# Matmul issue order inside the shared split-precision GEMM helper (`chunks` / `use`)

A Trainium2 kernel in Tile, reviewed for correctness before it was run.

## The reference

~~~python
import math
import jax, jax.numpy as jnp
from jax import lax
import numpy as np
D_MODEL = 2048
BATCH = 1
SEQ = 256
DEPTH = 1
N_META = 16
Q_BLOCK = 128
HEAD_DIM = 128
FOX_HEADS = 6
FOX_W = FOX_HEADS * HEAD_DIM
DIFF_HEADS = 4
DIFF_QK = 64
DIFF_V = 128
DIFF_W = DIFF_HEADS * DIFF_V
CONV_CH = 768
CONV_WIDTH = 31
MIX_W = FOX_W + DIFF_W + CONV_CH
D_FF = 5632
FFN_CONV = 3
EPS = 1e-6
SUBLN_EPS = 1e-5
FOX_SCALE = HEAD_DIM ** -0.5
DIFF_SCALE = DIFF_QK ** -0.5
O_FQ = 0
O_FK = O_FQ + FOX_W
O_FV = O_FK + FOX_W
O_FF = O_FV + FOX_W
O_DQ = O_FF + FOX_HEADS
O_DK = O_DQ + DIFF_HEADS * 2 * DIFF_QK
O_DV = O_DK + DIFF_HEADS * 2 * DIFF_QK
O_CG = O_DV + DIFF_W
N_IN = O_CG + 2 * CONV_CH
def rmsnorm(x, g, eps=EPS):
    xf = x.astype(jnp.float32)
    y = xf * lax.rsqrt(jnp.mean(xf * xf, axis=-1, keepdims=True) + eps)
    return (y * g.astype(jnp.float32)).astype(x.dtype)
def layernorm(x, g, b):
    xf = x.astype(jnp.float32)
    mu = jnp.mean(xf, axis=-1, keepdims=True)
    xc = xf - mu
    y = xc * lax.rsqrt(jnp.mean(xc * xc, axis=-1, keepdims=True) + EPS)
    return (y * g.astype(jnp.float32) + b.astype(jnp.float32)).astype(x.dtype)
def causal_dwconv(x, w):
    k = w.shape[0]
    return lax.conv_general_dilated(
        x, w[:, None, :].astype(x.dtype), window_strides=(1,), padding=[(k - 1, 0)],
        dimension_numbers=("NWC", "WIO", "NWC"), feature_group_count=x.shape[-1])
def query_blocks(length):
    return [(0, N_META)] + [(s, min(s + Q_BLOCK, length)) for s in range(N_META, length, Q_BLOCK)]
def causal_mask(start, end):
    return jnp.arange(end)[None, :] <= jnp.arange(start, end)[:, None]
def fox_attention(q, k, v, log_f):
    c = jnp.transpose(jnp.cumsum(log_f, axis=1), (0, 2, 1))
    outs = []
    for start, end in query_blocks(q.shape[1]):
        s = jnp.einsum("bqhd,bkhd->bhqk", q[:, start:end], k[:, :end],
                       preferred_element_type=jnp.float32) * FOX_SCALE
        s = s + c[:, :, start:end, None] - c[:, :, None, :end]
        s = jnp.where(causal_mask(start, end), s, -jnp.inf)
        p = jax.nn.softmax(s, axis=-1)
        outs.append(jnp.einsum("bhqk,bkhd->bqhd", p.astype(v.dtype), v[:, :end]))
    return jnp.concatenate(outs, axis=1)
def diff_attention(q1, q2, k1, k2, v, lam):
    outs = []
    for start, end in query_blocks(q1.shape[1]):
        mask = causal_mask(start, end)
        s1 = jnp.einsum("bqhd,bkhd->bhqk", q1[:, start:end], k1[:, :end],
                        preferred_element_type=jnp.float32) * DIFF_SCALE
        s2 = jnp.einsum("bqhd,bkhd->bhqk", q2[:, start:end], k2[:, :end],
                        preferred_element_type=jnp.float32) * DIFF_SCALE
        p1 = jax.nn.softmax(jnp.where(mask, s1, -jnp.inf), axis=-1)
        p2 = jax.nn.softmax(jnp.where(mask, s2, -jnp.inf), axis=-1)
        p = p1 - lam * p2
        outs.append(jnp.einsum("bhqk,bkhd->bqhd", p.astype(v.dtype), v[:, :end]))
    return jnp.concatenate(outs, axis=1)
def hybrid_mixer(h, layer, w_in, b_f, lam_q1, lam_k1, lam_q2, lam_k2, g_sub,
                 w_dw, b_dw, ln_g, ln_b, w_out):
    bsz, length, _ = h.shape
    proj = h @ w_in
    fq = proj[..., O_FQ:O_FK].reshape(bsz, length, FOX_HEADS, HEAD_DIM)
    fk = proj[..., O_FK:O_FV].reshape(bsz, length, FOX_HEADS, HEAD_DIM)
    fv = proj[..., O_FV:O_FF].reshape(bsz, length, FOX_HEADS, HEAD_DIM)
    log_f = jax.nn.log_sigmoid((proj[..., O_FF:O_DQ] + b_f).astype(jnp.float32))
    y_fox = fox_attention(fq, fk, fv, log_f).reshape(bsz, length, FOX_W)
    dq = proj[..., O_DQ:O_DK].reshape(bsz, length, DIFF_HEADS, 2, DIFF_QK)
    dk = proj[..., O_DK:O_DV].reshape(bsz, length, DIFF_HEADS, 2, DIFF_QK)
    dv = proj[..., O_DV:O_CG].reshape(bsz, length, DIFF_HEADS, DIFF_V)
    lam_init = 0.8 - 0.6 * math.exp(-0.3 * layer)
    lam = (jnp.exp(jnp.sum(lam_q1.astype(jnp.float32) * lam_k1.astype(jnp.float32)))
           - jnp.exp(jnp.sum(lam_q2.astype(jnp.float32) * lam_k2.astype(jnp.float32)))
           + lam_init)
    y_diff = diff_attention(dq[..., 0, :], dq[..., 1, :], dk[..., 0, :], dk[..., 1, :], dv, lam)
    y_diff = (rmsnorm(y_diff, g_sub, SUBLN_EPS) * (1.0 - lam_init)).reshape(bsz, length, DIFF_W)
    a = proj[..., O_CG:O_CG + CONV_CH]
    gt = proj[..., O_CG + CONV_CH:N_IN]
    u = a * jax.nn.sigmoid(gt)
    u = causal_dwconv(u, w_dw) + b_dw
    y_conv = jax.nn.silu(layernorm(u, ln_g, ln_b))
    y = jnp.concatenate([y_fox, y_diff, y_conv], axis=-1)
    return y @ w_out
def conv_gated_ffn(h, w_gate, w_up, w_conv, w_down):
    g = causal_dwconv(h @ w_gate, w_conv)
    return (jax.nn.silu(g) * (h @ w_up)) @ w_down
def first_inputs(seed: int = 0) -> dict:
    key = jax.random.key(seed)
    ks = jax.random.split(key, 24)
    f32 = jnp.float32
    def nrm(k, shape, scale):
        return jax.random.normal(k, shape, f32) * scale
    def gain(k, shape):
        return 1.0 + 0.05 * jax.random.normal(k, shape, f32)
    return {
        "x": nrm(ks[0], (BATCH, SEQ, D_MODEL), 1.0),
        "meta_tokens": nrm(ks[1], (N_META, D_MODEL), 1.0),
        "w_in": nrm(ks[2], (DEPTH, D_MODEL, N_IN), D_MODEL ** -0.5),
        "b_f": nrm(ks[3], (DEPTH, FOX_HEADS), 0.1),
        "lam_q1": nrm(ks[4], (DEPTH, DIFF_QK), 0.1),
        "lam_k1": nrm(ks[5], (DEPTH, DIFF_QK), 0.1),
        "lam_q2": nrm(ks[6], (DEPTH, DIFF_QK), 0.1),
        "lam_k2": nrm(ks[7], (DEPTH, DIFF_QK), 0.1),
        "g_sub": gain(ks[8], (DEPTH, DIFF_V)),
        "w_dw": nrm(ks[9], (DEPTH, CONV_WIDTH, CONV_CH), CONV_WIDTH ** -0.5),
        "b_dw": nrm(ks[10], (DEPTH, CONV_CH), 0.02),
        "ln_g": gain(ks[11], (DEPTH, CONV_CH)),
        "ln_b": nrm(ks[12], (DEPTH, CONV_CH), 0.02),
        "w_out": nrm(ks[13], (DEPTH, MIX_W, D_MODEL), MIX_W ** -0.5),
        "w_gate": nrm(ks[14], (DEPTH, D_MODEL, D_FF), D_MODEL ** -0.5),
        "w_up": nrm(ks[15], (DEPTH, D_MODEL, D_FF), D_MODEL ** -0.5),
        "w_ffn_conv": nrm(ks[16], (DEPTH, FFN_CONV, D_FF), FFN_CONV ** -0.5),
        "w_down": nrm(ks[17], (DEPTH, D_FF, D_MODEL), D_FF ** -0.5),
        "g_pre_mix": gain(ks[18], (DEPTH, D_MODEL)),
        "g_post_mix": gain(ks[19], (DEPTH, D_MODEL)),
        "g_pre_ffn": gain(ks[20], (DEPTH, D_MODEL)),
        "g_post_ffn": gain(ks[21], (DEPTH, D_MODEL)),
    }
def first_block(x, meta_tokens, w_in, b_f, lam_q1, lam_k1, lam_q2, lam_k2, g_sub,
              w_dw, b_dw, ln_g, ln_b, w_out, w_gate, w_up, w_ffn_conv, w_down,
              g_pre_mix, g_post_mix, g_pre_ffn, g_post_ffn):
    bsz = x.shape[0]
    meta = jnp.broadcast_to(meta_tokens.astype(x.dtype)[None], (bsz, N_META, x.shape[-1]))
    h = jnp.concatenate([meta, x], axis=1)
    for layer in range(DEPTH):
        m = hybrid_mixer(rmsnorm(h, g_pre_mix[layer]), layer, w_in[layer], b_f[layer],
                         lam_q1[layer], lam_k1[layer], lam_q2[layer], lam_k2[layer],
                         g_sub[layer], w_dw[layer], b_dw[layer], ln_g[layer], ln_b[layer],
                         w_out[layer])
        h = h + rmsnorm(m, g_post_mix[layer])
        f = conv_gated_ffn(rmsnorm(h, g_pre_ffn[layer]), w_gate[layer], w_up[layer],
                           w_ffn_conv[layer], w_down[layer])
        h = h + rmsnorm(f, g_post_ffn[layer])
    return h[:, N_META:]
ATTN_HEADS = 8
ATTN_WIDTH = ATTN_HEADS * HEAD_DIM
CONV_WIDTH_2 = D_MODEL // 2
CONV_K = 3
MOBA_BLOCK = 256
MOBA_TOP_K = 3
QUERY_CHUNK = 64
D_FF_2 = 4 * D_MODEL
PLE_DIM = 256
RMS_EPS = 1e-6
IN_SIZES = (ATTN_WIDTH, ATTN_WIDTH, ATTN_WIDTH, CONV_WIDTH_2, CONV_WIDTH_2, CONV_WIDTH_2, D_MODEL, D_MODEL)
IN_COLS = sum(IN_SIZES)
def rms_norm(x, g):
    xf = x.astype(jnp.float32)
    y = xf * lax.rsqrt(jnp.mean(xf * xf, axis=-1, keepdims=True) + RMS_EPS)
    return (y * g.astype(jnp.float32)).astype(x.dtype)
def moba_attention(q, k, v):
    B, H, S, hd = q.shape
    dt = q.dtype
    f32 = jnp.float32
    nb = -(-S // MOBA_BLOCK)
    pad = nb * MOBA_BLOCK - S
    kb = jnp.pad(k, ((0, 0), (0, 0), (0, pad), (0, 0))).reshape(B, H, nb, MOBA_BLOCK, hd)
    vb = jnp.pad(v, ((0, 0), (0, 0), (0, pad), (0, 0))).reshape(B, H, nb, MOBA_BLOCK, hd)
    q_blk = jnp.arange(S) // MOBA_BLOCK
    n_sel = min(MOBA_TOP_K, nb - 1)
    scale = HEAD_DIM ** -0.5
    if n_sel > 0:
        k_mean = jnp.mean(kb.astype(f32), axis=3)
        gate = jnp.einsum('bhsd,bhnd->bhsn', q.astype(f32), k_mean)
        past = jnp.arange(nb)[None, :] < q_blk[:, None]
        gate = jnp.where(past[None, None], gate, -jnp.inf)
        _, sel = lax.top_k(gate, n_sel)
        sel_valid = jnp.arange(n_sel)[None, :] < q_blk[:, None]
    bi = jnp.arange(B)[:, None, None, None]
    hi = jnp.arange(H)[None, :, None, None]
    def chunk(c):
        q0 = c * QUERY_CHUNK
        qc = lax.dynamic_slice_in_dim(q, q0, QUERY_CHUNK, axis=2)
        qpos = q0 + jnp.arange(QUERY_CHUNK)
        blk = q0 // MOBA_BLOCK
        k_own = lax.dynamic_index_in_dim(kb, blk, axis=2, keepdims=False)
        v_own = lax.dynamic_index_in_dim(vb, blk, axis=2, keepdims=False)
        kpos = blk * MOBA_BLOCK + jnp.arange(MOBA_BLOCK)
        s_own = jnp.einsum('bhqd,bhkd->bhqk', qc, k_own, preferred_element_type=f32) * scale
        s_own = jnp.where((kpos[None, :] <= qpos[:, None])[None, None], s_own, -jnp.inf)
        if n_sel > 0:
            sel_c = lax.dynamic_slice_in_dim(sel, q0, QUERY_CHUNK, axis=2)
            val_c = lax.dynamic_slice_in_dim(sel_valid, q0, QUERY_CHUNK, axis=0)
            k_sel = kb[bi, hi, sel_c]
            v_sel = vb[bi, hi, sel_c]
            s_sel = jnp.einsum('bhqd,bhqnkd->bhqnk', qc, k_sel, preferred_element_type=f32) * scale
            s_sel = jnp.where(val_c[None, None, :, :, None], s_sel, -jnp.inf)
            s = jnp.concatenate([s_sel.reshape(B, H, QUERY_CHUNK, n_sel * MOBA_BLOCK), s_own], axis=-1)
            probs = jax.nn.softmax(s, axis=-1)
            p_sel = probs[..., :n_sel * MOBA_BLOCK].reshape(B, H, QUERY_CHUNK, n_sel, MOBA_BLOCK)
            p_own = probs[..., n_sel * MOBA_BLOCK:]
            o = (jnp.einsum('bhqnk,bhqnkd->bhqd', p_sel.astype(dt), v_sel, preferred_element_type=f32)
                 + jnp.einsum('bhqk,bhkd->bhqd', p_own.astype(dt), v_own, preferred_element_type=f32))
        else:
            probs = jax.nn.softmax(s_own, axis=-1)
            o = jnp.einsum('bhqk,bhkd->bhqd', probs.astype(dt), v_own, preferred_element_type=f32)
        return o.astype(dt)
    out = lax.map(chunk, jnp.arange(S // QUERY_CHUNK))
    return out.transpose(1, 2, 0, 3, 4).reshape(B, H, S, hd)
def causal_depthwise_conv(u, w):
    C = u.shape[-1]
    return lax.conv_general_dilated(
        u, w[:, None, :].astype(u.dtype), window_strides=(1,), padding=[(CONV_K - 1, 0)],
        dimension_numbers=('NWC', 'WIO', 'NWC'), feature_group_count=C)
def second_inputs(seed: int = 0) -> dict:
    key = jax.random.key(seed)
    ks = jax.random.split(key, 16)
    f32 = jnp.float32
    def nrm(k, shape, scale):
        return jax.random.normal(k, shape, f32) * scale
    def gain(k, shape):
        return 1.0 + 0.05 * jax.random.normal(k, shape, f32)
    return {
        'x': nrm(ks[0], (BATCH, SEQ, D_MODEL), 1.0),
        'p': nrm(ks[1], (DEPTH, BATCH, SEQ, PLE_DIM), 1.0),
        'g_mix': gain(ks[2], (DEPTH, D_MODEL)),
        'w_in': nrm(ks[3], (DEPTH, D_MODEL, IN_COLS), D_MODEL ** -0.5),
        'g_q': gain(ks[4], (DEPTH, HEAD_DIM)),
        'g_k': gain(ks[5], (DEPTH, HEAD_DIM)),
        'w_conv': nrm(ks[6], (DEPTH, CONV_K, CONV_WIDTH_2), CONV_K ** -0.5),
        'w_attn_out': nrm(ks[7], (DEPTH, ATTN_WIDTH, D_MODEL), ATTN_WIDTH ** -0.5),
        'w_conv_out': nrm(ks[8], (DEPTH, CONV_WIDTH_2, D_MODEL), CONV_WIDTH_2 ** -0.5),
        'w_o': nrm(ks[9], (DEPTH, D_MODEL, D_MODEL), D_MODEL ** -0.5),
        'g_mlp': gain(ks[10], (DEPTH, D_MODEL)),
        'w_up': nrm(ks[11], (DEPTH, D_MODEL, D_FF_2), D_MODEL ** -0.5),
        'w_down': nrm(ks[12], (DEPTH, D_FF_2, D_MODEL), D_FF_2 ** -0.5),
        'g_ple': gain(ks[13], (DEPTH, D_MODEL)),
        'w_ple_gate': nrm(ks[14], (DEPTH, D_MODEL, D_MODEL), D_MODEL ** -0.5),
        'w_ple_proj': nrm(ks[15], (DEPTH, PLE_DIM, D_MODEL), PLE_DIM ** -0.5),
    }
def second_block(x, p, g_mix, w_in, g_q, g_k, w_conv, w_attn_out, w_conv_out, w_o,
              g_mlp, w_up, w_down, g_ple, w_ple_gate, w_ple_proj):
    B, S, D = x.shape
    cuts = [int(c) for c in np.cumsum(IN_SIZES)[:-1]]
    r = x
    for i in range(DEPTH):
        h = rms_norm(r, g_mix[i])
        z = h @ w_in[i]
        q, k, v, c_b, c_c, c_x, g_a, g_c = jnp.split(z, cuts, axis=-1)
        q = rms_norm(q.reshape(B, S, ATTN_HEADS, HEAD_DIM), g_q[i]).transpose(0, 2, 1, 3)
        k = rms_norm(k.reshape(B, S, ATTN_HEADS, HEAD_DIM), g_k[i]).transpose(0, 2, 1, 3)
        v = v.reshape(B, S, ATTN_HEADS, HEAD_DIM).transpose(0, 2, 1, 3)
        attn = moba_attention(q, k, v)
        y_attn = attn.transpose(0, 2, 1, 3).reshape(B, S, ATTN_WIDTH) @ w_attn_out[i]
        y_conv = (c_b * causal_depthwise_conv(c_c * c_x, w_conv[i])) @ w_conv_out[i]
        merged = jax.nn.sigmoid(g_a) * y_attn + jax.nn.sigmoid(g_c) * y_conv
        r = r + merged @ w_o[i]
        h = rms_norm(r, g_mlp[i])
        r = r + jnp.square(jax.nn.relu(h @ w_up[i])) @ w_down[i]
        h = rms_norm(r, g_ple[i])
        r = r + jax.nn.sigmoid(h @ w_ple_gate[i]) * (p[i] @ w_ple_proj[i])
    return r
def setup_inputs(seed=0):
    out = dict(first_inputs(seed))
    for name, value in second_inputs(seed + 1).items():
        if name != "x":
            out[name + "_2"] = value
    return out
def reference(
    x, meta_tokens, w_in, b_f, lam_q1, lam_k1, lam_q2, lam_k2, g_sub, w_dw, b_dw, ln_g, ln_b,
    w_out, w_gate, w_up, w_ffn_conv, w_down, g_pre_mix, g_post_mix, g_pre_ffn, g_post_ffn, p_2,
    g_mix_2, w_in_2, g_q_2, g_k_2, w_conv_2, w_attn_out_2, w_conv_out_2, w_o_2, g_mlp_2, w_up_2,
    w_down_2, g_ple_2, w_ple_gate_2, w_ple_proj_2,
):
    x = first_block(
        x, meta_tokens, w_in, b_f, lam_q1, lam_k1, lam_q2, lam_k2, g_sub, w_dw, b_dw, ln_g,
        ln_b, w_out, w_gate, w_up, w_ffn_conv, w_down, g_pre_mix, g_post_mix, g_pre_ffn,
        g_post_ffn,
    )
    return second_block(
        x, p_2, g_mix_2, w_in_2, g_q_2, g_k_2, w_conv_2, w_attn_out_2, w_conv_out_2, w_o_2,
        g_mlp_2, w_up_2, w_down_2, g_ple_2, w_ple_gate_2, w_ple_proj_2,
    )
_drawn_inputs = setup_inputs
def setup_inputs(seed=0):
    import zlib
    import numpy as np
    out = dict(_drawn_inputs(seed))
    spreads = {}
    factors = {'lam_k1': 3.216,
     'lam_q2': 3.403,
     'b_dw': 2.933,
     'ln_b': 5.603,
     'g_q_2': 8.0,
     'g_k_2': 8.0,
     'g_ple_2': 29.093}
    for name, (base, spread) in spreads.items():
        noise = np.random.default_rng([zlib.crc32(name.encode()), seed]).standard_normal(out[name].shape)
        drawn = base * np.exp(spread * noise) if base else spread * noise
        out[name] = __import__('jax').numpy.asarray(drawn.astype(out[name].dtype))
    for name, factor in factors.items():
        out[name] = (out[name] * factor).astype(out[name].dtype)
    return out
~~~

## The kernel before

This version passed the check below.

Parts that the change does not touch are left out, as marked.

~~~python
from collections import deque
from contextlib import ExitStack
import concourse.bass as bass
import concourse.tile as tile
from concourse import mybir
from concourse.masks import make_identity
from concourse._compat import with_exitstack
F32 = mybir.dt.float32
F32R = mybir.dt.float32r
I32 = mybir.dt.int32
AF = mybir.ActivationFunctionType
ALU = mybir.AluOpType
PSUM = bass.MemoryType.PSUM
P = 128
D = 2048
KT = D // P
META = 16
SEQ = 256
T1 = META + SEQ
TQ0 = META - 2
TQ = T1 - TQ0
DFF = 5632
NF = DFF // P
XW = 2 * KT * T1
DFF2 = 8192
NF2 = DFF2 // P
EPS = 1e-6
EPS_SUB = 1e-5
LAM_INIT = 0.8 - 0.6
CW = 31
BIG = 1e30
O_FQ, O_FK, O_FV, O_FF = 0, 768, 1536, 2304
O_DQ, O_DK, O_DV, O_CG = 2310, 2822, 3334, 3846
QB1 = [(TQ0, META - TQ0, META, 256 - TQ0), (META, P, META + P, 256 - META), (META + P, P, T1, P - META)]
KB1 = [(0, META), (META, P), (META + P, P)]
KB2 = [(0, P), (P, P)]
TB_, PT_ = 6, 2
QB2 = [(0, P, P, 256), (P, P, 2 * P, P)]
class Net:
    def __init__(self, ctx, tc):
        self.ctx, self.tc, self.nc = ctx, tc, tc.nc
        pool = lambda name, bufs, **k: ctx.enter_context(tc.tile_pool(name=name, bufs=bufs, **k))
        self.const = pool("const", 1)
        self.hp = pool("hp", 1)
        self.X = pool("X", 3)
        self.dram = pool("dram", 1, space=bass.MemoryType.DRAM)
        self.wst = pool("wst", 3)
        self.whp = pool("whp", 4)
        self.wlp = pool("wlp", 3)
        self.tmp = pool("tmp", 1)
        self.ps = pool("ps", 1, space=PSUM)
        self.mm, self.ax = deque(range(4)), deque(range(4, 8))
        self.units, self.fly, self.vec = deque(), [], deque()
        self.rate = self.rate_v = 1.0
        self.due = self.due_v = 0.0
        self.todo = self.held = None
        self.mark_pe = self.mark_dve = self.mark_act = self.mark_lo = None
        self.guard = ()
        self.uid = 0
    def banks(self, mm):
        while len(self.mm) < mm:
            self.mm.append(self.ax.popleft())
        while len(self.mm) > mm:
            self.ax.append(self.mm.popleft())
    def bank(self, q):
        i = q.popleft()
        q.append(i)
        return self.ps.tile([P, 512], F32, tag=f"b{i}", name=self.nm("ps"))
    def nm(self, s):
        self.uid += 1
        return f"{s}{self.uid}"
    def pairs(self, n, name="x"):
        t = self.X.tile([P, XW], F32R, tag="X", name=self.nm(name))
        return t[:, :2 * KT * n].rearrange("p (k s n) -> p k s n", s=2, n=n)
    def halves(self, name):
        t = self.X.tile([P, XW], F32, tag="X", name=self.nm(name))
        return t[:, :XW // 2], t[:, XW // 2:]
    def t(self, shape, tag, bufs, dt=F32):
        return self.tmp.tile(shape, dt, tag=tag, bufs=bufs, name=self.nm(tag))
    def small(self, n=8, dt=F32):
        return self.t([P, n], "col", 24, dt)
    def aux(self):
        return self.bank(self.ax)
    def tick(self):
        for u in self.fly:
            u.popleft()()
        self.fly = [u for u in self.fly if u]
        self.due += self.rate
        while self.due >= 1:
            self.due -= 1
            if self.units:
                self.begin()
        self.due_v += self.rate_v
        while self.due_v >= 1:
            self.due_v -= 1
            if self.vec:
                with self.behind(self.mark_lo):
                    self.vec.popleft()()
    def begin(self):
        u = deque(self.units.popleft())
        u.popleft()()
        if u:
            self.fly.append(u)
    def add(self, *stages):
        self.units.append(list(stages))
    def now(self, *stages):
        self.fly.append(deque(stages))
    def flush(self):
        self.sync()
        while self.units or self.fly:
            for u in self.fly:
                u.popleft()()
            self.fly = [u for u in self.fly if u]
            if self.units:
                self.begin()
    def flush_vec(self):
        while self.vec:
            self.vec.popleft()()
    def split(self, x, src, scale=None):
        self.split2(x[:, 0], x[:, 1], src, scale)
    def split2(self, hi, lo, src, scale=None):
        nc = self.nc
        if scale is None:
            nc.scalar.activation(hi, src, AF.Copy)
            return nc.vector.tensor_tensor(lo, src, hi.bitcast(F32), ALU.subtract)
        else:
            nc.scalar.activation(hi, src, AF.Copy, scale=scale)
            return nc.vector.scalar_tensor_tensor(lo, src, scale, hi.bitcast(F32), ALU.mult, ALU.subtract)
    def split_w(self, w):
        _, kn, cols = w.shape
        wh = self.whp.tile([P, 1024], F32R, tag="wh", name=self.nm("wh"))
        wl = self.wlp.tile([P, 1024], F32R, tag="wl", name=self.nm("wl"))
        wh = wh[:, :kn * cols].rearrange("p (k n) -> p k n", n=cols)
        wl = wl[:, :kn * cols].rearrange("p (k n) -> p k n", n=cols)
        with ExitStack() as st:
            for g in self.guard:
                st.enter_context(self.tc.issue_after(g.ins))
            self.mark_lo = self.split2(wh, wl, w)
        return wh, wl
    def load(self, W, r0, c, c0, cols):
        w = self.wst.tile([P, 2048], F32, tag="w", name=self.nm("w"))
        w = w[:, :c * cols].rearrange("p (k n) -> p k n", n=cols)
        self.nc.sync.dma_start(w, W[r0 * P:(r0 + c) * P, c0:c0 + cols].rearrange("(k p) n -> p k n", p=P))
        return w
    def gemm(self, *args, **kw):
        for use in self.chunks(*args, **kw):
            self.queue(use)
    def gemms(self, *specs, then=()):
        for uses, f in zip(zip(*[self.chunks(*s, ck=4) for s in specs], strict=True), then, strict=True):
            self.queue(*uses)
            f()
    def behind(self, ins):
        return self.tc.issue_after(ins.ins)
    def scaled(self, f):
        if self.held is None:
            f()
        else:
            self.held.append(f)
    def release(self, n):
        for _ in range(min(n, len(self.held))):
            self.held.pop(0)()
        if self.held:
            self.fly.append(deque([lambda: None, lambda: self.release(n)]))
        else:
            self.held = None
    def queue(self, *uses):
        self.sync()
        self.todo = uses
    def sync(self):
        if self.todo:
            todo, self.todo = self.todo, None
            for use in todo:
                use()
            self.tick()
    def chunks(self, W, c0, nt, rows, xs, n, evac, x0=0, ahead=None, ck=None, merge=True):
        nc = self.nc
        both = merge and 2 * n <= 512
        cols = nt * P
        ck = ck or 2048 // cols
        nk = len(rows)
        ps = []
        def use(parts, done, c):
            if not ps:
                ps.extend(self.bank(self.mm) for _ in range(nt))
            last = done + c == nk
            for k, j in [(k, j) for j in range(nt) for k in range(c)] if last else [(k, j) for k in range(c) for j in range(nt)]:
                wh, wl, i = parts[k]
                kk = done + k
                a = rows[kk][1]
                s = slice(j * P, (j + 1) * P)
                o = ps[j][:, :n]
                st, sp = kk == 0, kk == nk - 1
                xh = xs[:, a, 0, x0:x0 + n]
                if both:
                    o2 = ps[j].rearrange("p (s n) -> p s n", s=2)[:, :, :n]
                    nc.tensor.matmul(o2, wh[:, i, s], xs[:, a, :, x0:x0 + n], start=st, stop=False)
                else:
                    nc.tensor.matmul(o, wh[:, i, s], xh, start=st, stop=False)
                    nc.tensor.matmul(o, wh[:, i, s], xs[:, a, 1, x0:x0 + n], start=False, stop=False)
                nc.tensor.matmul(o, wl[:, i, s], xh, start=False, stop=sp)
                if last and k == c - 1:
                    evac(j, o, ps[j][:, 256:256 + n] if both else None)
        done = 0
        while done < nk:
            c = min(ck, nk - done)
            while rows[done + c - 1][0] - rows[done][0] != c - 1:
                c -= 1
            w = ahead.popleft() if ahead else self.load(W, rows[done][0], c, c0, cols)
            hk = max(1, 1024 // cols)
            parts = []
            for k0 in range(0, c, hk):
                kn = min(hk, c - k0)
                wh, wl = self.split_w(w[:, k0:k0 + kn])
                parts += [(wh, wl, i) for i in range(kn)]
            yield lambda parts=parts, done=done, c=c: use(parts, done, c)
            done += c
    def gemm_rows(self, W, c0, xs, evac):
        ps = []
        def use(parts, done):
            if not ps:
                ps.extend(self.bank(self.mm) for _ in range(2))
            last = done + len(parts) == KT
            n = range(len(parts))
            for i, b in [(i, b) for b in range(2) for i in n] if last else [(i, b) for i in n for b in range(2)]:
                wh, wl, j = parts[i]
                k = done + i
                xh, xl = (xs[:, k, s, b * P:(b + 1) * P] for s in range(2))
                self.nc.tensor.matmul(ps[b], xh, wh[:, j], start=k == 0, stop=False)
                self.nc.tensor.matmul(ps[b], xh, wl[:, j], start=False, stop=False)
                self.nc.tensor.matmul(ps[b], xl, wh[:, j], start=False, stop=k == KT - 1)
                if k == KT - 1:
                    evac(b, ps[b])
        for done in range(0, KT, 4):
            w = self.load(W, done, 4, c0, 512)
            parts = []
            for k0 in (0, 2):
                wh, wl = self.split_w(w[:, k0:k0 + 2])
                parts += [(wh, wl, i) for i in range(2)]
            self.queue(lambda parts=parts, done=done: use(parts, done))
    def total(self, out, a, b):
        self.nc.scalar.activation(out, b, AF.Copy)
        self.nc.vector.tensor_tensor(out, a, out, ALU.add)
    def rsqrt(self, ss, scale, eps, p, n):
        nc = self.nc
        x, y, t = (self.small() for _ in range(3))
        x, y, t = x[:p, :n], y[:p, :n], t[:p, :n]
        nc.vector.tensor_scalar(x, ss, scale, eps, ALU.mult, ALU.add)
        nc.vector.tensor_scalar(y.bitcast(I32), x.bitcast(I32), 1, None, ALU.logical_shift_right)
        nc.vector.tensor_scalar(y.bitcast(I32), y.bitcast(I32), -1, 0x5F3759DF, ALU.mult, ALU.add)
        for _ in range(3):
            nc.vector.tensor_tensor(t, y, y, ALU.mult)
            nc.vector.scalar_tensor_tensor(t, x, -0.5, t, ALU.mult, ALU.mult)
            self.mark_dve = nc.vector.scalar_tensor_tensor(y, t, 1.5, y, ALU.add, ALU.mult)
        return y
    def spread(self, cols, out):
        nc = self.nc
        ps = self.aux()
        o = 0
        for c, p in cols:
            nc.tensor.transpose(ps[:, o:o + p], c[:p].to_broadcast([p, P]), self.ident[:p, :p])
            o += p
        nc.scalar.activation(out[:, :o], ps[:, :o], AF.Copy)
    def blocks(self, n):
        return list(range(0, n - P, P)) + [n - P]
    def token_sums(self, acc, n):
        ps = self.aux()
        bl = self.blocks(n)
        for b, t0 in enumerate(bl):
            self.mark_pe = self.nc.tensor.matmul(ps[:, b:b + 1], acc[:, t0:t0 + P], self.ones, start=True, stop=True)
        return ps[:, :len(bl)]
    def token_rows(self, y, n, out):
        ps = self.aux()
        for b, t0 in enumerate(self.blocks(n)):
            self.mark_pe = self.nc.tensor.transpose(ps[:, t0:t0 + P], y[:, b:b + 1].to_broadcast([P, P]), self.ident)
        self.nc.scalar.activation(out[:, :n], ps[:, :n], AF.Copy)
    def rstd_cols(self, acc, n):
        return self.rsqrt(self.token_sums(acc, n), 1.0 / D, EPS, P, len(self.blocks(n)))
    def rstd_rows(self, acc, n, out):
        self.token_rows(self.rstd_cols(acc, n), n, out)
@with_exitstack
def body(ctx, tc, x, meta_tokens, w_in, b_f, lam_q1, lam_k1, lam_q2, lam_k2, g_sub, w_dw, b_dw, ln_g, ln_b,
         w_out, w_gate, w_up, w_ffn_conv, w_down, g_pre_mix, g_post_mix, g_pre_ffn, g_post_ffn, p_2,
         g_mix_2, w_in_2, g_q_2, g_k_2, w_conv_2, w_attn_out_2, w_conv_out_2, w_o_2, g_mlp_2, w_up_2,
         w_down_2, g_ple_2, w_ple_gate_2, w_ple_proj_2, out):
    nc = tc.nc
    N = Net(ctx, tc)
    V, S, PE = nc.vector, nc.scalar, nc.tensor
    w1 = w_in[0]
    full = [(k, k) for k in range(KT)]
    xt, pst = N.halves("tok")
    xt = xt[:, :2 * D].rearrange("p (b d) -> p b d", b=2)
    mt = pst[:META, 640:640 + D]
    pst = pst[:, :640].rearrange("p (s c) -> p s c", c=P)
    rows16 = lambda v: v[0].rearrange("(r c) -> r c", c=P)
    xr = x[0].rearrange("(b p) d -> p b d", p=P)
    nc.sync.dma_start(pst[:KT, 4], rows16(g_pre_mix))
    nc.sync.dma_start(mt, meta_tokens)
    first = deque()
    for q in range(4):
        nc.sync.dma_start(xt[:, :, q * 512:(q + 1) * 512], xr[:, :, q * 512:(q + 1) * 512])
        if q < 3:
            first.append(N.load(w1, 4 * q, 4, O_CG, 512))
    ident = N.const.tile([P, P], F32, name="ident")
    make_identity(nc, ident)
    N.ident = ident
    ones = N.const.tile([P, 1], F32, name="ones")
    V.memset(ones, 1.0)
    N.ones = ones
    mask = N.const.tile([P, 384], F32, name="mask")
    V.memset(mask, 0.0)
    nc.gpsimd.affine_select(mask, mask, pattern=[[-1, 384]], compare_op=ALU.is_ge, fill=-BIG, base=256, channel_multiplier=1)
    par = N.const.tile([P, 5, P], F32, name="par")
    where = {}
    used = [0, 0, 0, 0]
    def put(name, slot, src, n):
        nc.gpsimd.dma_start(pst[used[slot]:used[slot] + n, slot], src)
        where[name] = (slot, used[slot])
        used[slot] += n
    wdw = w_dw[0].rearrange("k (c p) -> (k c) p", p=P)
    wfc = w_ffn_conv[0].rearrange("k (c p) -> k c p", p=P)
    for name, v, n in (("ln_g", ln_g, 6), ("b_dw", b_dw, 6), ("g_sub", g_sub, 1), ("g_q", g_q_2, 1), ("g_k", g_k_2, 1),
                       ("g_post_mix", g_post_mix, KT), ("g_pre_ffn", g_pre_ffn, KT), ("g_post_ffn", g_post_ffn, KT),
                       ("g_mix_2", g_mix_2, KT), ("g_mlp_2", g_mlp_2, KT), ("g_ple_2", g_ple_2, KT)):
        put(name, 0, rows16(v), n)
    put("wdw0", 2, wdw[:126], 126)
    put("wdw1", 3, wdw[126:], 60)
    put("ln_b", 1, rows16(ln_b), 6)
    put("w_conv_2", 1, w_conv_2[0].rearrange("k (c p) -> (k c) p", p=P), 24)
    put("fc0", 1, wfc[0], NF)
    put("fc1", 1, wfc[1], NF)
    put("fc2", 3, wfc[2], NF)
    def col(name, i):
        if name == "g_pre_mix":
            return par[:, 4, i:i + 1]
        s, o = where[name]
        return par[:, s, o + i:o + i + 1]
    def wdw_col(k, c):
        i = k * 6 + c
        return col("wdw0", i) if i < 126 else col("wdw1", i - 126)
    def par_cols(slot, n):
        ps = N.aux()
        PE.transpose(ps[:, :n], pst[:n, slot], ident[:n, :n])
        V.tensor_copy(par[:, slot, :n], ps[:, :n])
    lam_in = N.const.tile([64, 4], F32, name="lam_in")
    for i, v in enumerate((lam_q1, lam_k1, lam_q2, lam_k2)):
        nc.gpsimd.dma_start(lam_in[:, i:i + 1], v.rearrange("o c -> c o"))
    bf = N.const.tile([6, 1], F32, name="bf")
    nc.gpsimd.dma_start(bf, b_f.rearrange("o c -> c o"))
    par_cols(4, KT)
    h = N.hp.tile([P, KT, TQ], F32, name="h")
    xs = N.pairs(T1)
    scr, fox = N.halves("scr")
    ss = N.t([P, 16], "ss", 1)
    S.activation(scr[:META, :D], mt, AF.Square, accum_out=ss[:META, 8:9])
    for k in range(KT):
        if k % 4 == 0:
            for b in range(2):
                S.activation(scr[:, :512], xt[:, b, k * P:k * P + 512], AF.Square, accum_out=ss[:, 4 * b + k // 4:4 * b + k // 4 + 1])
        ps = N.aux()
        PE.transpose(ps[:, :META], mt[:, k * P:(k + 1) * P], ident[:META, :META])
        for b in range(2):
            PE.transpose(ps[:, META + b * P:META + (b + 1) * P], xt[:, b, k * P:(k + 1) * P], ident)
        N.split(xs[:, k], ps[:, :T1], col("g_pre_mix", k))
        V.tensor_copy(h[:, k], ps[:, TQ0:T1])
    rB = N.t([P, T1], "rB", 3)
    def start_norm():
        sx = N.small(2)
        V.tensor_reduce(sx[:, :2], ss[:, :8].rearrange("p (b q) -> p b q", q=4), mybir.AxisListType.X, ALU.add)
        rx = N.rsqrt(sx[:, :2], 1.0 / D, EPS, P, 2)
        rm = N.rsqrt(ss[:META, 8:9], 1.0 / D, EPS, META, 1)
        N.spread([(rm, META), (rx[:, 0:1], P), (rx[:, 1:2], P)], rB)
    UPW = META + T1
    up = scr[:, :6 * UPW].rearrange("p (c t) -> p c t", t=UPW)
    cv = scr[:, 6 * UPW:6 * UPW + 6 * TQ].rearrange("p (c t) -> p c t", t=TQ)
    V.memset(up[:, :, :META], 0.0)
    def evac_a(i0):
        def f(j, ps, _):
            V.tensor_tensor(up[:, i0 + j, META:], ps, rB, ALU.mult)
        return f
    def evac_gt(i0):
        def f(j, ps, _):
            t = N.t([P, T1], "t", TB_)
            V.tensor_tensor(t, ps, rB, ALU.mult)
            s = N.t([P, T1], "t", TB_)
            S.activation(s, t, AF.Sigmoid)
            V.tensor_tensor(up[:, i0 + j, META:], up[:, i0 + j, META:], s, ALU.mult)
        return f
    def conv_piece(c, ks):
        def f():
            for k in ks:
                src = up[:, c, k:k + TQ]
                if k == 0:
                    V.tensor_scalar(cv[:, c], src, wdw_col(0, c), col("b_dw", c), ALU.mult, ALU.add)
                else:
                    V.scalar_tensor_tensor(cv[:, c], src, wdw_col(k, c), cv[:, c], ALU.mult, ALU.add)
        return f
    N.rate, N.rate_v = 1.0, 0.0
    N.add(start_norm)
    N.add(lambda: par_cols(0, used[0]), lambda: par_cols(2, used[2]), lambda: par_cols(3, used[3]), lambda: par_cols(1, used[1]))
    for i0, nt in ((0, 4), (4, 2)):
        N.gemm(w1, O_CG + i0 * P, nt, full, xs, T1, evac_a(i0), ahead=first)
        N.gemm(w1, O_CG + 768 + i0 * P, nt, full, xs, T1, evac_gt(i0))
        N.rate_v = 0.7
        for c in range(i0, i0 + nt):
            for k0 in range(0, CW, 6):
                N.vec.append(conv_piece(c, range(k0, min(CW, k0 + 6))))
    ys = N.pairs(TQ, "y")
    ckB = fox[:, :6 * T1].rearrange("p (c t) -> p c t", t=T1)
# ... lines 409 to 424 left out
    TB = [(0, P), (P, P), (2 * P, T1 - 2 * P)]
# ... lines 426 to 453 left out
    def evac_row(dst, scale=None, t0=0):
        def f(j, ps, ps2):
            d = dst[j]
            rb = rB[:, t0:t0 + d.shape[1]]
            if ps2 is not None:
                N.total(d, ps, ps2)
                ps = d
            if scale is None:
                N.scaled(lambda: V.tensor_tensor(d, ps, rb, ALU.mult))
            else:
                V.scalar_tensor_tensor(d, ps, scale, rb, ALU.mult, ALU.mult)
        return f
# ... lines 466 to 475 left out
    def v_rows(vt, blocks):
        def f(j, ps, ps2):
            t = N.t([P, T1], "t", TB_)
            n = blocks[-1][0] + blocks[-1][1]
            if ps2 is not None:
                N.total(t[:, :n], ps, ps2)
                ps = t[:, :n]
            def rows():
                pt = N.aux()
                for b, (t0, p) in enumerate(blocks):
                    PE.transpose(pt[:p, b * P:(b + 1) * P], t[:, t0:t0 + p], ident)
                rows_copy(vt[j], pt, blocks, P)
            def scale():
                V.tensor_tensor(t[:, :n], ps, rB[:, :n], ALU.mult)
                N.now(nop, rows)
            N.scaled(scale)
        return f
# ... lines 493 to 506 left out
    def vp(ptS, cols, blocks, vt, n):
# ... lines 508 to 510 left out
        return yps[:, :n]
    def softmax_top(s, r, nk, ps, add, scale=1.0):
        mx, sm = N.small(1), N.small(1)
        V.tensor_tensor_reduce(s[:r, :nk], ps[:r, :nk], add, scale, -3.0e38, ALU.add, ALU.max, mx[:r])
        V.tensor_scalar(mx[:r], mx[:r], -1.0, None, ALU.mult)
        S.activation(s[:r, :nk], s[:r, :nk], AF.Exp, bias=mx[:r], accum_out=sm[:r])
        return sm
    def y_out(yt, qb, ti, scale=None):
# ... lines 519 to 524 left out
    def fox_head(hd, q, k, vt):
        pT = []
        def block(g):
            t0, r, nk, mc = QB1[g]
            st = {}
            def top():
                ps = N.aux()
                PE.matmul(ps[:r, :nk], q[:, t0 - TQ0:t0 - TQ0 + r], k[:, :nk], start=True, stop=True)
                s = N.t([P, T1], "t", TB_)
                V.scalar_tensor_tensor(s[:r, :nk], mask[:r, mc:mc + nk], cq[:r, g, hd:hd + 1], ckB[:r, hd, :nk], ALU.add, ALU.subtract)
                sm = softmax_top(s, r, nk, ps, s[:r, :nk])
                rc = N.small(1)
                V.reciprocal(rc[:r], sm[:r])
                S.activation(s[:r, :nk], s[:r, :nk], AF.Copy, scale=rc[:r])
                st["s"] = s
            def mid():
                if g == 0:
                    pT.append(p_tile())
                p_rows(pT[0], st["s"], r, KB1[:g + 1], t0 - TQ0)
            def end():
                N.split(ys[:, hd], vp(pT[0], [q_[0] - TQ0 for q_ in QB1], KB1, vt, TQ))
            N.add(top, mid, *([end] if g == 2 else []))
        for g in range(3):
            block(g)
    sc = P ** -0.5
    N.rate, N.rate_v = 1.5, 0.7
    for hd in (0, 2, 4):
        q, k, vt = [long(TQ), long(TQ)], [long(), long()], [vtile(), vtile()]
        N.gemm(w1, O_FQ + hd * P, 2, full, xs, TQ, evac_row(q, sc, TQ0), x0=TQ0)
        N.gemm(w1, O_FK + hd * P, 2, full, xs, T1, evac_row(k))
        N.gemm(w1, O_FV + hd * P, 2, full, xs, T1, v_rows(vt, KB1))
        fox_head(hd, q[0], k[0], vt[0])
        fox_head(hd + 1, q[1], k[1], vt[1])
    nlam = N.const.tile([P, 1], F32, name="nlam")
    gsub = N.const.tile([P, 1], F32, name="gsub")
# ... lines 560 to 569 left out
    def diff_head(hd, q, k, vt):
# ... lines 571 to 574 left out
        def block(g):
            t0, r, nk, mc = QB1[g]
            st = {}
            def top():
                ss_, ms_ = [], []
                for i in range(2):
                    ps = N.aux()
                    PE.matmul(ps[:r, :nk], q[64 * i:64 * i + 64, t0 - TQ0:t0 - TQ0 + r], k[64 * i:64 * i + 64, :nk], start=True, stop=True)
                    s = N.t([P, T1], "t", TB_)
                    ms_.append(softmax_top(s, r, nk, ps, mask[:r, mc:mc + nk]))
                    ss_.append(s)
                rc, f2 = N.small(2), N.small(1)
                V.reciprocal(rc[:r, 0:1], ms_[0][:r])
                V.reciprocal(rc[:r, 1:2], ms_[1][:r])
                V.scalar_tensor_tensor(f2[:r], rc[:r, 1:2], nlam[:r], ms_[0][:r], ALU.mult, ALU.mult)
                V.scalar_tensor_tensor(ss_[0][:r, :nk], ss_[1][:r, :nk], f2[:r], ss_[0][:r, :nk], ALU.mult, ALU.add)
                st.update(s=ss_[0], rc=rc)
            def mid():
                if g == 0:
                    y.append(p_tile())
                p_rows(y[0], st["s"], r, KB1[:g + 1], t0 - TQ0)
            def end():
                yt = y_of(g)
                yps = pv(y[0][:, :, t0 - TQ0:], r, KB1[:g + 1], vt)
                S.activation(yt[:r], yps[:r, :P], AF.Copy, scale=st["rc"][:r, 0:1])
                sq, s2 = N.t([P, T1], "t", TB_), N.small(1)
                S.activation(sq[:r, :P], yt[:r], AF.Square, accum_out=s2[:r])
                rs = N.rsqrt(s2[:r], 1.0 / P, EPS_SUB, r, 1)
                S.activation(yt[:r], yt[:r], AF.Copy, scale=rs)
            out_ = [lambda: y_out([y_of(b) for b in range(3)], QB1, 6 + hd, gsub)] if g == 2 else []
            N.add(top, mid, end, *out_)
        for g in range(3):
# ... lines 607 to 636 left out
    N.add(lam_work)
    N.vec.append(lambda: N.now(lambda: ln_sum(cv), ln_mean, ln_center, ln_var, ln_rows, ln_out((0, 1)), ln_out((2, 3)), ln_out((4, 5))))
    for hd in (0, 2):
        q, k, vt = [long(TQ), long(TQ)], [long(), long()], [vtile(), vtile()]
        N.gemm(w1, O_DQ + hd * P, 2, full, xs, TQ, evac_row(q, 0.125, TQ0), x0=TQ0)
        N.gemm(w1, O_DK + hd * P, 2, full, xs, T1, evac_row(k))
        N.gemm(w1, O_DV + hd * P, 2, full, xs, T1, v_rows(vt, KB1))
        diff_head(hd, q[0], k[0], vt[0])
        diff_head(hd + 1, q[1], k[1], vt[1])
    emb = N.dram.tile([P, 2, D], F32, name="emb")
    def embed_rows():
        pt = N.wst.tile([P, 2048], F32, tag="w", name=N.nm("pt"))
        pt = pt[:, :512].rearrange("p (b d) -> p b d", b=2)
        nc.sync.dma_start(pt, p_2[0, 0].rearrange("(b p) d -> p b d", p=P))
        pl = N.whp.tile([P, 1024], F32R, tag="wh", name=N.nm("pl"))
# ... lines 652 to 658 left out
    def embed(pl, i0):
        w = N.load(w_ple_proj_2[0], 0, 2, i0 * P, 512)
        wh, wl = N.split_w(w)
        def tile_(b, o):
            ps = N.bank(N.mm)[:, :SEQ]
            for k in range(2):
                xh, xl = (pl[:, k, s, b * P:(b + 1) * P] for s in range(2))
                PE.matmul(ps, xh, wh[:, k, o:o + SEQ], start=k == 0, stop=False)
                PE.matmul(ps, xh, wl[:, k, o:o + SEQ], start=False, stop=False)
                PE.matmul(ps, xl, wh[:, k, o:o + SEQ], start=False, stop=k == 1)
            t = long(SEQ)
            S.activation(t, ps, AF.Copy)
# ... lines 671 to 685 left out
    def square_acc(acc, src, n, first):
        if first:
            S.activation(acc, src, AF.Square)
        else:
            t = N.t([P, T1], "t", TB_)
            N.mark_act = S.activation(t[:, :n], src, AF.Square)
# ... lines 692 to 699 left out
    for i0 in range(0, KT, 4):
        if i0 == 12:
            pl = embed_rows()
        rows = [(k, k) for k in range(10, 16)] + [(k, k) for k in range(6, 10)]
        N.gemm(wo, i0 * P, 4, rows, ys, TQ, evac_m(i0))
    def post_norm(src, acc, n, gname, hv, gnext, xs, fill, cut, rel):
        N.sync()
# ... lines 707 to 729 left out
        def squares():
            for k in range(KT):
                square_acc(acc2[:, :n], hv[:, k], n, k == 0)
        def rows():
            N.rstd_rows(acc2[:, :n], n, rB_)
            N.release(rel)
        update(range(4))
        N.held = []
        return [lambda: update(range(4, 8)), lambda: update(range(8, 12)), lambda: update(range(12, 16)), squares], rows, rB_
    xs = N.pairs(TQ)
    N.banks(6)
# ... lines 741 to 745 left out
    def gate_up(tiles, hid):
        for i0 in range(0, len(tiles), 4):
# ... lines 748 to 764 left out
            def evac_u(j, ps, ps2, i0=i0, s=s, two=two):
                u = vtile()[:, :2].rearrange("p b c -> p (b c)") if two else N.t([P, T1], "t", TB_)[:, :SEQ]
                N.total(u, ps, ps2)
                def gated():
# ... lines 769 to 772 left out
            if two:
                N.gemms((wg, c0, 4, full, xs, TQ, evac_g), (wu, c0, 2, full, xs, SEQ, evac_u, 2), then=then)
                N.now(nop, rows1)
                N.gemm(wu, c0 + 2 * P, 2, full, xs, SEQ, lambda j, a, b, f=evac_u: f(j + 2, a, b), x0=2)
            else:
                N.gemm(wg, c0, 4, full, xs, TQ, evac_g)
                N.gemm(wu, c0, 4, full, xs, SEQ, evac_u, x0=2)
    def down(W, tiles, hid, evac, before_last=None):
        for i0 in range(0, KT, 4):
            if i0 == 12 and before_last:
                before_last()
            N.gemm(W, i0 * P, 4, [(f, i) for i, f in enumerate(tiles)], hid, SEQ, evac(i0))
    def evac_f_(first, last):
        def e(i0):
            def f(j, ps, ps2):
                i = i0 + j
                if first:
                    N.total(fo[:, i], ps, ps2)
                else:
                    V.tensor_tensor(fo[:, i], ps2, fo[:, i], ALU.add)
                    V.tensor_tensor(fo[:, i], ps, fo[:, i], ALU.add)
                if last:
                    square_acc(acc[:, :SEQ], fo[:, i], SEQ, i == 0)
            return f
# ... lines 797 to 799 left out
    for ci, tiles in enumerate(chunks):
        hid = hids[:, 8 * (ci % 2):8 * (ci % 2) + 8]
        gate_up(tiles, hid)
        if prev:
            down(wd, *prev, evac_f_(ci == 1, False))
        prev = (tiles, hid)
    got = []
    down(wd, *prev, evac_f_(False, True), lambda: got.append(embed_rows()))
    pl = got[0]
    xs = N.pairs(SEQ)
    then, rows2, rB = post_norm(fo, acc, SEQ, "g_post_ffn", r, "g_mix_2", xs, embed(pl, 8) + embed(pl, 12), 4, 6)
    w2 = w_in_2[0]
    gq = N.const.tile([P, 1], F32, name="gq")
    V.tensor_scalar(gq, col("g_q", 0), sc, None, ALU.mult)
    ys = N.pairs(SEQ, "y")
    def head2(hd, q, k, vt, rq):
        pT = []
        def block(g):
            t0, r_, nk, mc = QB2[g]
            st = {}
            def top():
                ps = N.aux()
                PE.matmul(ps[:r_, :nk], q[:, t0:t0 + r_], k[:, :nk], start=True, stop=True)
                s = N.t([P, T1], "t", TB_)
                sm = softmax_top(s, r_, nk, ps, mask[:r_, mc:mc + nk], rq["c"][:, g:g + 1])
                rc = N.small(1)
                V.reciprocal(rc[:r_], sm[:r_])
                S.activation(s[:r_, :nk], s[:r_, :nk], AF.Copy, scale=rc[:r_])
                st["s"] = s
            def mid():
                if g == 0:
                    pT.append(p_tile())
                p_rows(pT[0], st["s"], r_, KB2[:g + 1], t0)
            def end():
                N.split(ys[:, hd], vp(pT[0], [t for t, _ in KB2], KB2, vt, SEQ))
            N.add(nop, nop, top, mid, *([end] if g == 1 else []))
        block(0)
        block(1)
    def qk_norm(q, k, rq):
        st = {}
        def squares():
            st["sq"] = []
            for src in (q, k):
                sq = N.t([P, T1], "t", TB_)
                S.activation(sq[:, :SEQ], src, AF.Square)
                st["sq"].append(sq)
        def sums():
            ps = N.aux()
            for i, sq in enumerate(st["sq"]):
                for b, (t0, p) in enumerate(KB2):
                    PE.matmul(ps[:, 2 * i + b:2 * i + b + 1], sq[:, t0:t0 + p], ones, start=True, stop=True)
# ... lines 851 to 860 left out
    for hd in range(0, 8, 2):
# ... lines 862 to 870 left out
        if hd == 0:
            N.gemms(*specs, then=then)
            N.banks(4)
            N.now(nop, rows2, heads)
        else:
            for s in specs:
                N.gemm(*s)
# ... lines 878 to 880 left out
    CX = SEQ + 2
# ... lines 882 to 921 left out
    for i0 in range(0, KT, 4):
# ... lines 923 to 944 left out
        N.gemm(w_conv_out_2[0], i0 * P, 4, hi8, ys, SEQ, evac_co)
    def evac_r(gname, acc, xs, last):
        def e(i0):
            def f(j, ps, ps2):
                i = i0 + j
                V.tensor_tensor(r[:, i], ps2, r[:, i], ALU.add)
                V.tensor_tensor(r[:, i], ps, r[:, i], ALU.add)
                if last:
                    N.split(xs[:, i], r[:, i], col(gname, i))
                    square_acc(acc[:, :SEQ], r[:, i], SEQ, i == 0)
# ... lines 955 to 978 left out
    for ci, tiles in enumerate(chunks):
        hid = hids[:, 8 * (ci % 2):8 * (ci % 2) + 8]
        up2(tiles, hid)
        if prev:
            down(w_down_2[0], *prev, evac_r(None, None, None, False))
        prev = (tiles, hid)
    xs = N.pairs(SEQ)
# ... lines 986 to 1002 left out
    N.sync()
    N.now(lambda: rs.append(N.rstd_cols(acc[:, :SEQ], SEQ)), rows_r(0), rows_r(4), rows_r(8), rows_r(12))
    for i0 in range(0, KT, 4):
        def evac_pg(b, ps, i0=i0):
            parts = ((0, 256), (256, 256)) if i0 == KT - 4 and b else ((0, 512),)
            for o, n in parts:
                c = slice(i0 * P + o, i0 * P + o + n)
                t = ot[:, b, c]
                S.activation(t, ps[:, o:o + n], AF.Sigmoid, scale=rs[0][:, b:b + 1])
                V.tensor_tensor(t, ep[:, b, c], t, ALU.mult)
                V.tensor_tensor(t, t, rt[:, b, c], ALU.add)
                (nc.sync if o else nc.scalar).dma_start(orow[:, b, c], t)
        N.gemm_rows(w_ple_gate_2[0], i0 * P, xs, evac_pg)
    N.flush()
_INS = ["x", "meta_tokens", "w_in", "b_f", "lam_q1", "lam_k1", "lam_q2", "lam_k2", "g_sub", "w_dw", "b_dw", "ln_g", "ln_b",
# ... lines 1018 to 1020 left out
_OUTS = [((1, SEQ, D), "float32")]
def kernel(**inputs):
    import numpy as _np
    import concourse.bacc as _bacc
    from concourse.bass_utils import run_bass_kernel_spmd as _run
    nc = _bacc.Bacc("TRN2", target_bir_lowering=False, num_devices=1)
    arrays, args = {}, []
    for name in _INS:
        a = _np.ascontiguousarray(inputs[name])
        arrays[f"in_{name}_dram"] = a
        args.append(nc.dram_tensor(f"in_{name}_dram", a.shape, mybir.dt.from_np(a.dtype), kind="ExternalInput").ap())
    for i, (shape, dtype) in enumerate(_OUTS):
        dt = mybir.dt.from_np(_np.dtype(dtype))
        args.append(nc.dram_tensor(f"out_{i}_dram", shape, dt, kind="ExternalOutput").ap())
# ... lines 1035 to 1039 left out
~~~

## The change

Each GEMM multiplies split weights (`wh`, `wl`) with split activations, and the old loop issued the high and low products of each (k, j) side by side. The new loop groups the k rows that share one split weight tile and issues all of the group's `wh` products first, then its `wl` products. TensorE can then start on the ScalarE-written high part while VectorE is still producing the low part. The last chunk keeps its j-major order, so each output tile is still evacuated as soon as it is complete.

~~~diff
--- before.py
+++ after.py
@@ -182,25 +182,35 @@
         def use(parts, done, c):
             if not ps:
                 ps.extend(self.bank(self.mm) for _ in range(nt))
             last = done + c == nk
-            for k, j in [(k, j) for j in range(nt) for k in range(c)] if last else [(k, j) for k in range(c) for j in range(nt)]:
-                wh, wl, i = parts[k]
-                kk = done + k
-                a = rows[kk][1]
-                s = slice(j * P, (j + 1) * P)
-                o = ps[j][:, :n]
-                st, sp = kk == 0, kk == nk - 1
-                xh = xs[:, a, 0, x0:x0 + n]
-                if both:
-                    o2 = ps[j].rearrange("p (s n) -> p s n", s=2)[:, :, :n]
-                    nc.tensor.matmul(o2, wh[:, i, s], xs[:, a, :, x0:x0 + n], start=st, stop=False)
+            groups = []
+            for k in range(c):
+                if groups and parts[groups[-1][0]][0] is parts[k][0]:
+                    groups[-1].append(k)
                 else:
-                    nc.tensor.matmul(o, wh[:, i, s], xh, start=st, stop=False)
-                    nc.tensor.matmul(o, wh[:, i, s], xs[:, a, 1, x0:x0 + n], start=False, stop=False)
-                nc.tensor.matmul(o, wl[:, i, s], xh, start=False, stop=sp)
-                if last and k == c - 1:
-                    evac(j, o, ps[j][:, 256:256 + n] if both else None)
+                    groups.append([k])
+            order = [[(k, j) for k in g] for j in range(nt) for g in groups] if last else [[(k, j) for k in g for j in range(nt)] for g in groups]
+            for some in order:
+                for k, j in some:
+                    wh, _, i = parts[k]
+                    kk = done + k
+                    a = rows[kk][1]
+                    lhs = wh[:, i, j * P:(j + 1) * P]
+                    if both:
+                        o2 = ps[j].rearrange("p (s n) -> p s n", s=2)[:, :, :n]
+                        nc.tensor.matmul(o2, lhs, xs[:, a, :, x0:x0 + n], start=kk == 0, stop=False)
+                    else:
+                        o = ps[j][:, :n]
+                        nc.tensor.matmul(o, lhs, xs[:, a, 0, x0:x0 + n], start=kk == 0, stop=False)
+                        nc.tensor.matmul(o, lhs, xs[:, a, 1, x0:x0 + n], start=False, stop=False)
+                for k, j in some:
+                    _, wl, i = parts[k]
+                    kk = done + k
+                    o = ps[j][:, :n]
+                    nc.tensor.matmul(o, wl[:, i, j * P:(j + 1) * P], xs[:, rows[kk][1], 0, x0:x0 + n], start=False, stop=kk == nk - 1)
+                    if last and k == c - 1:
+                        evac(j, o, ps[j][:, 256:256 + n] if both else None)
         done = 0
         while done < nk:
             c = min(ck, nk - done)
             while rows[done + c - 1][0] - rows[done][0] != c - 1:
~~~

## The check

The check is the build for the chip, then a run in the instruction-level simulator with its race detector on. The run must end, and the outputs must be finite and agree with the reference within bounds. The ways it can end:

A. it passes
B. a data race: two accesses to the same memory (SBUF, PSUM or DRAM) that nothing orders, a PSUM bank conflict among them
C. a semaphore race: a wait that different increments can meet, or an increment or clear that is not ordered with a wait and can change what the wait sees
D. deadlock or hang: instructions wait on each other for ever, whether the build finds the cycle, the simulator stops, or the run times out
E. NaN or inf turns up in an output or on the way
F. wrong values: finite, but they differ from the reference by more than the check allows
G. a read of memory that was never written or still holds another tile's data, or an access out of bounds
H. the build refuses the kernel: no space, an operand or instruction that the hardware rules do not allow, or a check of the builder such as low-precision accumulation
I. the chip stops the program with an error

## The review, before the run

The change is confined to `use` in `chunks`. Loads, `split_w`, pools, bank rotation, `evac` bodies and `tick` are untouched. The question is whether permuting matmuls within one `use` breaks an accumulation, a slot release or an evacuation.

**PSUM start flags.** For each bank j, the first matmul traced must be the one with `start=kk == 0`. In a non-last chunk, group 0 begins with k=0 for every j in the `wh` loop. In a last chunk that is also the first, each j begins with group 0, k=0. The `wl` matmuls all use `start=False` and come after the group's `wh` matmuls. With `both`, the starting matmul covers columns 0..n and 256..256+n, so both halves are overwritten before anything adds to them. Without `both`, the high product starts the bank and the low-activation product adds to it. No second start reaches a bank that is open.

**Stop and evacuation.** `stop=kk == nk - 1` can hold only in the last chunk. There the order is j, then group. For a given j, the `wl` matmul at k=c-1 comes after all of that j's `wh` matmuls, earlier groups included. `evac(j, ...)` follows it, before j+1 begins, as in the old code. The order of `t`, `col` and bank first writes that evacuations cause is therefore unchanged.

**Coverage.** Take nt=4: cols=512, ck=4, hk=2, giving groups [0,1] and [2,3]. Take nt=2: cols=256, ck=8, hk=4, giving two groups of four, or one group when `gemms` passes ck=4. The broken run in `wo` (rows 14, 15) has c=2 and one group. Every (k, j) appears once in each loop. The identity test `parts[...][0] is parts[k][0]` works because `parts +=` repeats the same `wh` view for each i. Distinct calls return distinct objects, and all of them are alive in `parts`.

**Indices.** The activation row is `rows[kk][1]` in both loops, with `x0:x0 + n` in both. The weight column slice is the same `j * P:(j + 1) * P`. `wl` still multiplies only the high activation (index 0).

**Weight slots.** This deserves the least trust. `wlp` has 3 buffers. With two parts per chunk, the split of chunk n+1 is traced before the use of chunk n, so the fourth `wl` waits for the first to be released. If the reorder had put all `wh` of a chunk ahead of all `wl`, that release would hang on later tiles.

Grouping by tile prevents this. The last reader of group 0's `wl` depends only on group 0's `wh`, its own `wl`, and activations and bank state that the old order needed too. In the j-major last chunk, the first `wl` is still released at j=nt-1, group 0, as before. The three-GEMM `gemms` round uses 3 `wh` and 3 `wl` with one group each, and gains no new ancestor. `wh` slots come free earlier or at the same point. No new cycle appears through `guard` or `mark_lo`, since those edges are created outside this loop and the last reader of each slot gains no new ancestor.

**Races.** No semaphores are hand-written. Every access goes through pool tiles, so Tile orders matmuls, splits and evacuations. No `tick` runs inside a `use`, so no reader or writer of `xs`, `ys` or `hid` changes its place relative to the matmuls as a set.

**Build rules.** Operand shapes, dtypes and the 512-column limit are the same instructions in another order. `_` is used only as a throwaway, and all names in the comprehensions resolve.

**Numerics.** The same products are summed in fp32 with a slightly different order. Low products are small and join a few terms later, so the effect is at rounding level. The large `g_q_2` and `g_k_2` gains sharpen the softmax but do not turn reordering noise into a visible error.

A 95%, B 0.5%, C 0.3%, D 2%, E 0.3%, F 1%, G 0.4%, H 0.4%, I 0.1%

Forecast: A.

## The result

The version passed the check. It also gave the right result on a Trainium2 chip.

## Why

The change permutes the matmuls inside one `use` and leaves every other instruction where it was. It holds because the old order's conditions survive the permutation.

**Start of each bank.** Each j owns one `[P, 512]` fp32 tile, which is one bank. The Trainium skill's page "PSUM — Partial Sum Buffer" says that a first matmul clears the written-bits of the whole bank on the quadrants it writes, and later ones add where a bit is set. The first matmul into `ps[j]` is the k=0 high product with `start=kk == 0`. All low products are issued later with `start=False`. With n=256 (`both`), that one start covers both column halves. With n=258 or 272, `2 * n <= 512` is false, so the second high matmul follows with `start=False`. Had the low loop stood first, on a chip the later start would have overwritten group 0's low products (not run).

**Evacuation.** `if last and k == c - 1` stands in the low loop, right after the matmul whose `stop=kk == nk - 1` can be true. In the last chunk `order` is j first, then groups, so by then bank j has received every high and low product. Moved into the high loop, the same test would have evacuated before the group's low products (not run).

**Pairing of weights and activations.** Both loops take `kk = done + k` and `rows[kk][1]`, and both use `x0:x0 + n`. For `wo`, rows 10 to 15 then 6 to 9 give chunks of 4, 2 and 4; the chunk of 2 is one group, the others two. Each (k, j) occurs once in each loop.

**Weight slots.** Take nt=4, with two `wl` tiles per chunk and three slots. The generator splits chunk n+1 before `queue` calls `sync`, which traces the use of chunk n. In code order the waiter, the second low split of chunk n+1, therefore stands before the holder's last readers, the group 0 low matmuls of chunk n. Those readers need `wh` and `wl` of group 0, and banks and activations that the old order needed too; in a last chunk, group 1 matmuls of the same chunk stand before them, as they did in the old order. All these splits stand before the waiter. The readers need nothing from chunk n+1, so no cycle closes through this slot. The gate and up `gemms` call makes 2 + 1 pairs per round, and the same argument applies.

**The identity test.** `parts[groups[-1][0]][0] is parts[k][0]` is true within one `split_w` call, because `parts +=` stores the same view for each i. Had each entry stored its own slice, every group would have had one k: the old order in the last chunk, and in other chunks the nt high products of one k before its nt low ones. That would be correct by this reading, with shorter runs of high products (not run).

**Numerics.** The same products enter in another order. The check accepted the sums, and the chip run agreed.

**Not settled.** No timing is shown, so whether the high products now start ahead of the low splits' completion in practice is open. The `specs` of the second block and the setting of `guard` are in lines left out; the passed build covers them, but they cannot be traced here. No variant of the order was run.

## On a chip

A simulator pass by itself leaves open whether PSUM accumulates in the new order on silicon as modelled, since the PSUM page warns that a mistake in accumulation flags gives wrong numbers and no error there. The result shown closes this for the values: the chip's output was right. Nothing shown tells the effect on run time.

## The review in hindsight

The forecast was right. The deciding steps were the placement of the evacuation, behind a `wl` matmul that "comes after all of that j's `wh` matmuls, earlier groups included", and the statement that the last reader of group 0's `wl` depends only on group 0's own tiles, activations and bank state.

Two points in the weight-slot section are loose. "If the reorder had put all `wh` of a chunk ahead of all `wl`, that release would hang on later tiles" suggests more danger than there is. The later tile would be the second `wh` of the same chunk, whose split stands in code before the waiting split of the next chunk. That order would delay the release, but by this reading it closes no cycle (not run).

"The three-GEMM `gemms` round uses 3 `wh` and 3 `wl` with one group each" rests on `specs` that are left out. The call whose specs are printed has two GEMMs: gate with nt=4 and two groups, up with nt=2 and one. Its total is also three pairs, so the conclusion stands, but that call was not counted.

## What to carry to other kernels

When accumulating matmuls are reordered, check for each PSUM bank that the one start still comes first, and that the evacuation still follows the last product of every kind, not just the last k. Then find, for each tag with fewer buffers than tiles in flight, the last use that frees a slot, and list what it now needs; unless another slot of the tag can come free, it must not include the instruction waiting for the slot or anything that depends on it. Here, grouping by the tile that is released kept that list unchanged, as far as the printed code shows.
